# A change to a kernel

A Trainium2 kernel in Tile for eight cores. Each change is traced through the code before it is run; then its result is given, and at the end why.

## The inputs

From the reference program:

~~~python
D_MODEL = 1024
BATCH = 1
SEQ = 1024
DEPTH = 1
CHUNK = 64
MIX_WIDTH = D_MODEL
CONV_WIDTH = MIX_WIDTH // 2
RET_WIDTH = MIX_WIDTH - CONV_WIDTH
RET_HEADS = 4
RET_HEAD_DIM = RET_WIDTH // RET_HEADS
CONV_KERNEL = 31
D_FF = 4 * D_MODEL
ROPE_BASE = 10000.0
EPS = 1e-6
IN_WIDTH = 2 * CONV_WIDTH + 4 * RET_WIDTH
kernel_name = "hybrid_conv_retention_encoder"
_first_inputs = setup_float32
_narrow_inputs = setup_float32
_drawn_inputs = setup_float32
def setup_float32(seed: int = 0) -> dict:
    key = jax.random.key(0)
    ks = jax.random.split(key, 16)
    f32 = jnp.float32
    nrm = lambda k, shape, scale: jax.random.normal(k, shape, f32) * scale
    return {
        "x": nrm(ks[0], (BATCH, SEQ, D_MODEL), 1.0),
        "norm1_g": 1.0 + nrm(ks[1], (DEPTH, D_MODEL), 0.02),
        "w_in": nrm(ks[2], (DEPTH, D_MODEL, IN_WIDTH), D_MODEL ** -0.5),
        "conv_w": nrm(ks[3], (DEPTH, CONV_KERNEL, CONV_WIDTH), CONV_KERNEL ** -0.5),
        "conv_b": nrm(ks[4], (DEPTH, CONV_WIDTH), 0.02),
        "conv_ln_g": 1.0 + nrm(ks[5], (DEPTH, CONV_WIDTH), 0.02),
        "conv_ln_b": nrm(ks[6], (DEPTH, CONV_WIDTH), 0.02),
        "ret_norm_g": 1.0 + nrm(ks[7], (DEPTH, RET_WIDTH), 0.02),
        "w_out": nrm(ks[8], (DEPTH, MIX_WIDTH, D_MODEL), MIX_WIDTH ** -0.5),
        "norm2_g": 1.0 + nrm(ks[9], (DEPTH, D_MODEL), 0.02),
        "w_ff1": nrm(ks[10], (DEPTH, D_MODEL, D_FF), D_MODEL ** -0.5),
        "w_ff2": nrm(ks[11], (DEPTH, D_FF, D_MODEL), D_FF ** -0.5),
        "final_g": 1.0 + nrm(ks[12], (D_MODEL,), 0.02),
    }
def setup_float32(seed=0):
    import zlib
    import numpy as np
    out = dict(_first_inputs(seed))
    spreads = {}
    factors = {'norm1_g': 2.859,
     'conv_b': 15.958,
     'conv_ln_g': 46.488,
     'conv_ln_b': 52.475,
     'ret_norm_g': 20.415,
     'norm2_g': 10.484,
     'final_g': 8.263}
    for name, (base, spread) in spreads.items():
        noise = np.random.default_rng([zlib.crc32(name.encode()), seed]).standard_normal(out[name].shape)
        drawn = base * np.exp(spread * noise) if base else spread * noise
        out[name] = __import__('jax').numpy.asarray(drawn.astype(out[name].dtype))
    for name, factor in factors.items():
        out[name] = (out[name] * factor).astype(out[name].dtype)
    return out
def setup_float32(seed=0):
    out = dict(_narrow_inputs(seed))
    wider = {'conv_ln_g': 4.18, 'conv_ln_b': 3.82, 'ret_norm_g': 3.73, 'final_g': 3.23}
    for name, times in wider.items():
        mean = out[name].mean()
        out[name] = (mean + times * (out[name] - mean)).astype(out[name].dtype)
    return out
def setup_float32(seed=0):
    import zlib
    import numpy as np
    out = dict(_drawn_inputs(seed))
    spreads = {}
    factors = {}
    for name, (base, spread) in spreads.items():
        noise = np.random.default_rng([zlib.crc32(name.encode()), seed]).standard_normal(out[name].shape)
        drawn = base * np.exp(spread * noise) if base else spread * noise
        out[name] = __import__('jax').numpy.asarray(drawn.astype(out[name].dtype))
    for name, factor in factors.items():
        out[name] = (out[name] * factor).astype(out[name].dtype)
    return out
def setup_inputs():
    return {k: jnp.asarray(v).astype(jnp.bfloat16) for k, v in setup_float32(0).items()}
~~~

## The kernel

This version passes the check below. Lines that stand in the diff are not repeated here, as marked.

~~~python
import numpy as np
import ml_dtypes
import concourse.bass as bass
from concourse import mybir
from concourse.libnrt import (
    get_dma_mask_from_physical,
    logical_to_physical_core_id,
    PhysicalAddress,
)
BF = mybir.dt.bfloat16
F32 = mybir.dt.float32
ALU = mybir.AluOpType
ACTF = mybir.ActivationFunctionType
ENG = mybir.EngineType
EPS = 1e-6
S, D, H, HD = 1024, 1024, 4, 128
NT = 31
P = 128
FF_LOC = 2048
def input_shard_spec():
    return {
        "w_ff1": (None, None, "hbm"),
        "w_ff2": (None, "hbm", None),
    }
TA = 128 + 64 + 16 + 24 + 62
TB = 512 + 512 + 256
def _tables():
    pos = np.arange(S, dtype=np.float64)
    inv = 10000.0 ** (-np.arange(0, HD, 2, dtype=np.float64) / HD)
    ang = pos[:, None] * inv[None, :]
    lg = np.log(1.0 - np.exp2(-5.0 - np.arange(H, dtype=np.float64)))
    gq = np.exp(lg[None, :] * (pos[:, None] - 512.0))
    gk = np.exp(-lg[None, :] * (pos[:, None] - 512.0)) * HD ** -0.5
    j = np.arange(P)[:, None]
    i = np.arange(P)[None, :]
    ta = np.zeros((8, P, TA))
    tb = np.zeros((8, P, TB))
    for r in range(8):
        par = r % 2
        blocks = (r, r ^ 1)
        heads = (2 * par, 2 * par + 1)
        cs, sn = [], []
        for gt in (gk, gq):
            for b in blocks:
                rows = slice(b * P, (b + 1) * P)
                for h in heads:
                    cs.append(np.cos(ang[rows]) * gt[rows, h : h + 1])
                    sn.append(np.sin(ang[rows]) * gt[rows, h : h + 1])
        dm = []
        for h in heads:
            same = (j // 64) == (i // 64)
            dm.append(np.where(i >= j, 1.0, np.where(same, np.exp(2.0 * lg[h] * (j - i)), 0.0)))
        tb[r] = np.concatenate(cs + sn + dm, axis=1)
        mask = np.zeros((P, 16))
        for s in range(8):
            mask[:, s] = float(s % 2 == par and s // 2 < r // 2)
        mask[0:32, 8] = float(blocks[0] > 0)
        mask[32:64, 8] = float(blocks[1] > 0)
# ... lines 59 to 65 stand in the diff
        sel = np.zeros((P, 62))
        for a in range(2):
            for t in range(NT):
                sel[t * 4 + 2 * par + a, a * NT + t] = 0.5
        ta[r] = np.concatenate([np.eye(P), np.tile(np.eye(64), (2, 1)), mask, perm, sel], axis=1)
    f = ml_dtypes.bfloat16
    return ta.reshape(8 * P, TA).astype(f), tb.reshape(8 * P, TB).astype(f)
def _peer(arm, rank):
    base = arm.logical - arm.logical % 8
    phys = logical_to_physical_core_id(base + rank, arm.node_id_4, trn_type="TRN2")
    pa = PhysicalAddress.from_phys(phys % 128, node_id=arm.node_id_4)
    mask = get_dma_mask_from_physical(arm.pa.phys, pa.phys)
    return pa, mask
def kernel(tc, ins, outs):
    nc = tc.nc
    out = outs[0]
    V, A, G, T = nc.vector, nc.scalar, nc.gpsimd, nc.tensor
    MUL, ADD, SUB = ALU.mult, ALU.add, ALU.subtract
    groups = [list(range(8))]
    ta_np, tb_np = _tables()
    taba = nc.inline_tensor(ta_np, name="taba")
    tabb = nc.inline_tensor(tb_np, name="tabb")
    pid = nc.partition_id()
    par = pid % 2
    npar = (pid + 1) % 2
    row0 = pid * P
    prow0 = (pid // 2) * 256 + npar * P
    halo0 = ((pid + 7) % 8) * P + 96
    phalo0 = (((pid // 2) * 2 + npar + 7) % 8) * P + 96
    x = ins["x"]
    w_in = ins["w_in"][0]
    def gate(ins_, *after):
        for a in after:
            tc.add_manual_dep(
                ins_.ins,
                a.ins.name,
                mybir.DependencyInfo(mybir.DependencyClass.Sync, mybir.DependencyReason.DATA),
                reason="load after",
            )
    from contextlib import ExitStack
    with ExitStack() as es:
        es.enter_context(nc.allow_low_precision("bf16 matmul operands"))
        wp = es.enter_context(tc.tile_pool(name="wp", bufs=1))
        sp = es.enter_context(tc.tile_pool(name="sp", bufs=1))
        rp = es.enter_context(tc.tile_pool(name="rp", bufs=2))
        pm = es.enter_context(tc.tile_pool(name="pm", bufs=4, space=bass.MemoryType.PSUM))
        pt = es.enter_context(tc.tile_pool(name="pt", bufs=2, space=bass.MemoryType.PSUM))
        pc = es.enter_context(tc.tile_pool(name="pc", bufs=1, space=bass.MemoryType.PSUM))
        def bank(name):
            return pm.tile([P, 512], F32, name=name, tag="mm")
        def tbank(name):
            return pt.tile([P, 8, P], BF, name=name, tag="tp")
# ... lines 118 to 124 stand in the diff
        gat = S_([P, 8, D], "gat")
        es.enter_context(
            tc.manual_schedule(engines={ENG.PE, ENG.Activation, ENG.DVE, ENG.SP})
        )
        ca = S_([P, TA], "ca")
        cb = S_([P, TB], "cb")
# ... lines 131 to 137 stand in the diff
        wg = wp.tile([P, 8, 256], BF, name="wg")
        wag = wp.tile([P, 8, 2, 256], BF, name="wag", tag="wag")
        wo = wp.tile([P, 8, D], BF, name="wo")
        w1 = wp.tile([P, 8, FF_LOC], BF, name="w1")
        w2 = wp.tile([P, 16, D], BF, name="w2")
        ld = nc.sync.dma_start
        ld(out=xo[:, 0], in_=x[0, bass.ds(row0, P), :])
# ... lines 145 to 192 stand in the diff
            sems=7,
        ) as cc:
            s_state, s_c, s_r, s_h, s_f, s_g0, s_g1 = cc.sems
            def to_peer(dst, src, sem):
                for arm in tc.SwitchCoreId(engines=[ENG.Pool], n=128):
                    pa, mask = _peer(arm, (arm.logical % 8) ^ 1)
                    cc.remote_dma(dst, src, remote_sem=sem, pid=pa.pnc, routing_id=pa.rid, dma_engine_mask=mask)
                    cc.wait_inc(sem, mask.bit_count(), acquire=[dst])
            pwm = bank("pwm")
            for _ in range(7):
                T.matmul(pwm[:], zer[:, 0:P], zer[:], start=True, stop=True)
            tp1 = bank("tp1")
            T.matmul(tp1[:, 0:8], n1r[:], ident[0:8, 0:8], start=True, stop=True)
# ... lines 206 to 232 stand in the diff
                    w64[:, ct],
                    r64.unsqueeze(1).to_broadcast([P, NT, 64]),
                    wT[:, ct].unsqueeze(2).to_broadcast([P, NT, 64]),
                    MUL,
                )
            kq = S_([P, 8, P], "kq")
            rot = S_([P, 8, P], "rot")
            tA = S_([P, 8, P], "tA")
            tB = S_([P, 8, P], "tB")
            vb = S_([P, 4, P], "vb")
            def rotary(sl):
                q4 = kq[:, sl].rearrange("p h (t c) -> p h t c", t=2)
                a4 = tA[:, sl].rearrange("p h (t c) -> p h t c", t=2)
                b4 = tB[:, sl].rearrange("p h (t c) -> p h t c", t=2)
                o4 = rot[:, sl].rearrange("p h (t c) -> p h t c", t=2)
                c3, s3 = cosT[:, sl], sinT[:, sl]
                V.tensor_tensor(a4, q4, c3.unsqueeze(2).to_broadcast([P, 4, 2, 64]), MUL)
                V.tensor_tensor(b4[:, :, 0, :], q4[:, :, 1, :], s3, MUL)
                V.tensor_tensor(b4[:, :, 1, :], q4[:, :, 0, :], s3, MUL)
                V.tensor_tensor(o4[:, :, 0, :], a4[:, :, 0, :], b4[:, :, 0, :], SUB)
                V.tensor_tensor(o4[:, :, 1, :], a4[:, :, 1, :], b4[:, :, 1, :], ADD)
            def flat(ap):
                return ap.rearrange("p a c -> p (a c)")
            for b in range(2):
                pkv = bank("pkv")
                for k in range(8):
                    T.matmul(
                        pkv[:],
                        xg[:, k, b * 160 + 32 : b * 160 + 160],
                        wkv[:, k].rearrange("p t c -> p (t c)"),
# ... lines 263 to 285 stand in the diff
                    T.matmul(
                        pq[:, b * 256 : b * 256 + 256],
                        xg[:, k, b * 160 + 32 : b * 160 + 160],
                        wq[:, k, :],
                        start=k == 0,
# ... lines 291 to 297 stand in the diff
            for h in range(2):
                for b in range(2):
                    T.matmul(
                        pT[:, h * P : (h + 1) * P], rot[:, 2 * b + h, :], vb[:, 2 * b + h, :], start=b == 0, stop=b == 1
                    )
            for c in range(4):
                T.matmul(pS[:, c * P : (c + 1) * P], rot[:, c, :], vb[:, c, :], start=True, stop=True)
            st_mine = S_([P, 256], "st_mine")
            A.activation(st_mine[:], pT[:, 0:256], ACTF.Copy)
            inc_s = cc.remote_dma_broadcast_einops(
                sall[:], st_mine[:], remote_sem=s_state, repeat="R p f -> S p R f"
            )
            trig_s = cc.last_trigger
            cc.wait_inc(s_state, inc_s, acquire=[sall[:]])
            for a, base in ((2, 512), (3, 512), (0, 0), (1, 0)):
                off = (par if a % 2 == 0 else npar) * 256 + base
                d = ld(
                    out=wo[:, 2 * a : 2 * a + 2, :],
                    in_=ins["w_out"][0][bass.ds(off, 256), :].rearrange("(k p) c -> p k c", p=P),
                )
                gate(d, trig_s)
            w1s = ins["w_ff1"][0].rearrange("(k p) c -> p k c", p=P)
            w2s = ins["w_ff2"][0].rearrange("(k p) c -> p k c", p=P)
            for f in range(2):
                ld(out=w1[:, :, f * 512 : (f + 1) * 512], in_=w1s[:, :, f * 512 : (f + 1) * 512])
            mI = S_([P, 8, P], "mI")
            G.tensor_tensor(
                mI[:], ident.unsqueeze(1).to_broadcast([P, 8, P]), msk[:, 0:8].unsqueeze(2).to_broadcast([P, 8, P]), MUL
            )
# ... lines 327 to 343 stand in the diff
            qkT = S_([P, 8, P], "qkT")
            for ct in range(2):
                pag = [bank("pga"), bank("pgb")]
                for half in (1, 0):
                    for k in range(8):
                        T.matmul(
                            pag[half][:, 0:320],
                            wag[:, k, half, ct * P : (ct + 1) * P],
                            xg[:, k, :],
                            start=k == 0,
                            stop=k == 7,
                        )
# ... lines 356 to 368 stand in the diff
            for c in range(4):
                T.matmul(psc[:, c * P : (c + 1) * P], qkT[:, c, :], qkT[:, 4 + c, :], start=True, stop=True)
            sm = S_([P, 4, P], "sm")
            V.tensor_tensor(
                sm[:].rearrange("p (b h) c -> p b (h c)", b=2),
                psc[:].rearrange("p (b h c) -> p b (h c)", b=2, c=P),
                flat(dm).unsqueeze(1).to_broadcast([P, 2, 256]),
# ... lines 376 to 385 stand in the diff
                    for i in range(2):
                        jj = t % 2
                        last = T.matmul(
                            pcv[i][64 * jj : 64 * jj + 64, ct, :],
                            w64[64 * i : 64 * i + 64, ct, t, :],
                            h3[64 * i : 64 * i + 64, :, 2 + t : 2 + t + P],
                            start=t < 2,
                            stop=t >= NT - 2,
# ... lines 394 to 408 stand in the diff
                for k in range(8):
                    T.matmul(
                        pg[:, b * 256 : b * 256 + 256],
                        xg[:, k, b * 160 + 32 : b * 160 + 160],
                        wg[:, k, :],
                        start=k == 0,
# ... lines 415 to 421 stand in the diff
                hs = slice(c * P, (c + 1) * P)
                T.matmul(po[:, hs], sm[:, c, :], vb[:, c, :], start=True, stop=False)
# ... lines 424 to 463 stand in the diff
                    for a in range(len(kk)):
                        T.matmul(
                            pw[n][:],
                            src[:, a, :],
                            wo[:, kk[a], n * 512 : (n + 1) * 512],
# ... lines 469 to 508 stand in the diff
            th2 = tbank("th2")
            hT2 = S_([P, 8, P], "hT2")
            for n in range(2):
                ns = slice(n * 512, (n + 1) * 512)
# ... lines 513 to 524 stand in the diff
                d = ld(out=w2[:, 4 * f : 4 * f + 4], in_=w2s[:, 4 * f : 4 * f + 4])
                gate(d, ht_i)
            ld(out=fg[:], in_=ins["final_g"][:].unsqueeze(0).to_broadcast([P, D]))
            for n in range(2):
                ns = slice(n * 512, (n + 1) * 512)
                V.tensor_tensor(x2[:, ns], pw[n][:], xo[:, 0, ns], ADD)
            ss2 = S_([P, 1], "ss2", F32)
            r2 = S_([P, 1], "r2", F32)
            hid = wp.tile([P, 2, 16, P], BF, name="hid", tag="wkv")
            hidv = hid[:].rearrange("p b f c -> p f b c")
            src = (hT2, hpar)
            def relu2(dst, pf):
                rl = rp.tile([P, 512], BF, name="rl")
                A.activation(rl[:], pf[:], ACTF.Relu)
                return rl
            for b in range(2):
                pf = bank("pf")
                for f in range(4):
                    for k in range(8):
                        T.matmul(
                            pf[:, f * P : (f + 1) * P],
                            w1[:, k, f * P : (f + 1) * P],
                            src[b][:, k, :],
                            start=k == 0,
                            stop=k == 7,
                        )
                rl = rp.tile([P, 512], BF, name="rl")
                A.activation(rl[:], pf[:], ACTF.Relu)
                V.tensor_tensor(hid[:, b, 0:4, :].rearrange("p f c -> p (f c)"), rl[:], rl[:], MUL)
                if b == 0:
                    A.activation(junk[:], x2[:], ACTF.Square, scale=1.0 / 32, accum_out=ss2[:])
                    V.tensor_scalar(r2[:], ss2[:], EPS, None, ADD)
                    V.reciprocal(r2[:], r2[:])
            for f in range(4, 16):
                for b in range(2):
                    if f % 4 == 0 and b == 0:
                        pfs = [bank("pf"), bank("pf")]
                    for k in range(8):
                        T.matmul(
                            pfs[b][:, (f % 4) * P : (f % 4 + 1) * P],
                            w1[:, k, f * P : (f + 1) * P],
                            src[b][:, k, :],
                            start=k == 0,
                            stop=k == 7,
                        )
                if f % 4 == 3:
                    for b in range(2):
                        rl = rp.tile([P, 512], BF, name="rl")
                        A.activation(rl[:], pfs[b][:], ACTF.Relu)
                        V.tensor_tensor(
                            hid[:, b, f - 3 : f + 1, :].rearrange("p f c -> p (f c)"), rl[:], rl[:], MUL
                        )
            fsend = S_([P, D], "fsend", tag="mI")
            for n in range(2):
                pp = bank("pp")
                for f in range(16):
                    T.matmul(pp[:], hid[:, 1, f, :], w2[:, f, n * 512 : (n + 1) * 512], start=f == 0, stop=f == 15)
                A.activation(fsend[:, n * 512 : (n + 1) * 512], pp[:], ACTF.Copy)
# ... lines 583 to 601 stand in the diff
            for arm in tc.SwitchCoreId(engines=[ENG.Pool], n=128):
                r = arm.logical % 8
                pa, mask = _peer(arm, 0)
                tot = 0
                if r == 0:
                    base = arm.logical - arm.logical % 8
                    for o in range(8):
                        srcp = logical_to_physical_core_id(base + o, arm.node_id_4, trn_type="TRN2")
                        tot += get_dma_mask_from_physical(srcp % 128, arm.pa.phys).bit_count()
                for n in range(2):
                    cc.remote_dma(
                        gat[:, r, n * 512 : (n + 1) * 512],
                        fin[n][:],
                        remote_sem=(s_g0, s_g1)[n],
                        pid=pa.pnc,
                        routing_id=pa.rid,
                        dma_engine_mask=mask,
                    )
                if r == 0:
                    for n in range(2):
                        cc.wait_inc((s_g0, s_g1)[n], tot, acquire=[gat[:, :, n * 512 : (n + 1) * 512]])
            for n in range(2):
                ld(
                    out=out[0].rearrange("(r p) c -> p r c", p=P)[:, :, n * 512 : (n + 1) * 512],
                    in_=gat[:, :, n * 512 : (n + 1) * 512],
                )
~~~

## The check

Each version is built for the chip and then run in the instruction-level simulator with its race detector on. The run must end, and the outputs must be finite and agree with the reference within bounds. A version can fail by a data race, a semaphore race, a deadlock, NaN or inf, wrong values, a read of memory that it has not written, or a refusal by the build. The simulator fills memory that was never written with NaN and refuses most reads of bytes that still belong to an earlier tile. Tile gives a tile its slot at its first write; tiles of one tag take their slots in the order in which the code first writes them, while other ready work may be reordered; a deadlock over slots is found when the kernel is built.

## Change 1, to the kernel above

~~~diff
--- before.py
+++ after.py
@@ -59,7 +59,7 @@
         mask[:, 9] = par
         mask[:, 10] = 1 - par
         own = [2 * par, 2 * par + 1, 2 - 2 * par, 3 - 2 * par]
-        order = list(range(8)) + [8 + g * 4 + o for g in range(4) for o in own]
+        order = list(range(8)) + [8 + g * 4 + o for g in range(3) for o in own]
         perm = np.zeros((P, 24))
         for c, o in enumerate(order):
             perm[o, c] = 1.0
@@ -118,7 +118,7 @@
         def S_(shape, name, dt=BF, tag=None):
             return sp.tile(shape, dt, name=name, tag=tag or name)
         sall = S_([P, 8, 256], "sall")
-        crecv = S_([P, 2, P], "crecv")
+        crecv = S_([P, 256], "crecv")
         rrecv = S_([P, 2, P], "rrecv")
         hpar = S_([P, 8, P], "hpar")
         fpar = S_([P, D], "fpar")
@@ -131,7 +131,8 @@
         xo = S_([P, 2, D], "xo")
         xh = S_([64, D], "xh")
         n1r = S_([8, P], "n1r")
-        prow = S_([24, P], "prow")
+        prow = S_([20, P], "prow")
+        cbr = S_([1, 256], "cbr")
         cwr = S_([124, P], "cwr")
         wkv = wp.tile([P, 8, 2, 256], BF, name="wkv", tag="wkv")
         wq = wp.tile([P, 8, 256], BF, name="wq")
@@ -145,48 +146,49 @@
         nc.scalar.dma_start(out=ca[:], in_=taba[bass.ds(row0, P), :])
         nc.scalar.dma_start(out=n1r[:], in_=ins["norm1_g"].rearrange("o (a c) -> (o a) c", c=P))
         ld(out=xo[:, 1], in_=x[0, bass.ds(prow0, P), :])
-        nc.scalar.dma_start(out=cwr[:], in_=ins["conv_w"].rearrange("o t (a c) -> (o t a) c", c=P))
         wkv_src = w_in[:, 1536:2560].rearrange("(k p) (t c) -> p k t c", p=P, c=512)
-        for hf in range(2):
+        def wkv_load(hf):
             for t in range(2):
                 ld(out=wkv[:, 4 * hf : 4 * hf + 4, t], in_=wkv_src[:, 4 * hf : 4 * hf + 4, t, bass.ds(par * 256, 256)])
+        wkv_load(0)
+        ld(out=cwr[:], in_=ins["conv_w"].rearrange("o t (a c) -> (o t a) c", c=P))
+        wkv_load(1)
         ld(out=xh[0:32], in_=x[0, bass.ds(halo0, 32), :])
         ld(out=xh[32:64], in_=x[0, bass.ds(phalo0, 32), :])
         ld(out=cb[:], in_=tabb[bass.ds(row0, P), :])
         ld(out=wq[:], in_=w_in[:, 1024:1536].rearrange("(k p) c -> p k c", p=P)[:, :, bass.ds(par * 256, 256)])
         wag_src = w_in[:, 0:1024].rearrange("(k p) (t c) -> p k t c", p=P, c=512)
-        for t in range(2):
+        for t in (1, 0):
             ld(out=wag[:, :, t], in_=wag_src[:, :, t, bass.ds(par * 256, 256)])
-        for k, (nm, n) in enumerate(
-            [("norm2_g", 8), ("conv_b", 4), ("conv_ln_g", 4), ("conv_ln_b", 4), ("ret_norm_g", 4)]
-        ):
-            o = [0, 8, 12, 16, 20][k]
+        ld(out=wg[:], in_=w_in[:, 2560:3072].rearrange("(k p) c -> p k c", p=P)[:, :, bass.ds(par * 256, 256)])
+        for k, (nm, n) in enumerate([("norm2_g", 8), ("conv_ln_g", 4), ("conv_ln_b", 4), ("ret_norm_g", 4)]):
+            o = [0, 8, 12, 16][k]
             ld(out=prow[o : o + n, :], in_=ins[nm].rearrange("o (a c) -> (o a) c", c=P))
-        ld(out=wg[:], in_=w_in[:, 2560:3072].rearrange("(k p) c -> p k c", p=P)[:, :, bass.ds(par * 256, 256)])
+        ld(out=cbr[:], in_=ins["conv_b"][:, bass.ds(par * 256, 256)])
         cosT = cb[:, 0:512].rearrange("p (h c) -> p h c", c=64)
         sinT = cb[:, 512:1024].rearrange("p (h c) -> p h c", c=64)
         dm = cb[:, 1024:1280].rearrange("p (h c) -> p h c", c=P)
         ident = ca[:, 0:128]
         r64 = ca[:, 128:192]
         msk = ca[:, 192:208]
-        perm = ca[0:24, 208:232]
+        perm = ca[0:20, 208:228]
         selw = ca[0:124, 232:294]
         warm = S_([P, 1], "warm", F32)
         V.memset(warm[:], 0.0)
         A.activation(warm[:], warm[:], ACTF.Silu)
         zer = S_([P, 512], "zer")
         V.memset(zer[:], 0.0)
-        onec = S_([P, 1], "onec")
-        V.memset(onec[:], 1.0 / 512)
-        onesf = S_([P, P], "onesf", F32)
-        V.memset(onesf[:], 1.0)
+        ones1 = S_([1, P], "ones1")
+        V.memset(ones1[:], 1.0)
         mh = S_([P, 4], "mh", F32)
         V.memset(mh[:], -0.5)
-        V.memset(gat[:], 0.0)
+        V.memset(gat[:, 0:4], 0.0)
+        G.memset(gat[:, 4:8], 0.0)
         def rsq(dst, src, n=1):
-            p = dst.shape[0]
             G.tensor_scalar(dst, src, EPS, None, ADD)
-            G.tensor_tensor(dst, dst, mh[0:p, 0:n], ALU.pow)
+            G.tensor_tensor(dst, dst, mh[0 : dst.shape[0], 0:n], ALU.pow)
+        def sumsq(junk, src, scale, acc):
+            V.scalar_tensor_tensor(junk, src, scale, src, MUL, MUL, accum_out=acc)
         with tc.collective(
             replica_groups=groups,
             shared_outs=[sall[:], crecv[:], rrecv[:], hpar[:], fpar[:], gat[:]],
@@ -206,27 +208,40 @@
             g1 = S_([P, 8], "g1", F32)
             V.tensor_copy(g1[:], tp1[:, 0:8])
             xg = S_([P, 8, 320], "xg")
-            tx0 = tbank("tx0")
-            for k in range(8):
-                T.transpose(tx0[:, k, :], xo[:, 0, k * P : (k + 1) * P], ident)
-            for q in range(2):
-                ks = slice(4 * q, 4 * q + 4)
-                V.tensor_tensor(xg[:, ks, 32:160], tx0[:, ks, :], g1[:, ks].unsqueeze(2).to_broadcast([P, 4, P]), MUL)
+            xg4 = xg[:].rearrange("p k (b c) -> p k b c", b=2)
+            xs = S_([P, 2, D], "xs")
             ss1 = S_([P, 2], "ss1", F32)
+            r1 = S_([P, 2], "r1", F32)
             junk = S_([P, D], "junk")
+            junkv = S_([P, D], "junkv")
             A.activation(junk[:], xo[:, 0], ACTF.Square, scale=1.0 / 32, accum_out=ss1[:, 0:1])
-            T.matmul(tp1[:, 64:126], cwr[:], selw, start=True, stop=True)
+            rsq(r1[:, 0:1], ss1[:, 0:1])
+            sumsq(junkv[:], xo[:, 1], 1.0 / D, ss1[:, 1:2])
+            rsq(r1[:, 1:2], ss1[:, 1:2])
+            for b in range(2):
+                V.tensor_scalar(xs[:, b], xo[:, b], r1[:, b : b + 1], None, MUL)
+                tx = tbank("tx")
+                for k in range(8):
+                    T.transpose(tx[:, k, :], xs[:, b, k * P : (k + 1) * P], ident)
+                for q in range(2):
+                    ks = slice(4 * q, 4 * q + 4)
+                    if b and q:
+                        for k in range(4, 8):
+                            A.activation(xg4[:, k, b, 32:160], tx[:, k, :], ACTF.Copy, scale=g1[:, k : k + 1])
+                    else:
+                        V.tensor_tensor(
+                            xg4[:, ks, b, 32:160], tx[:, ks, :], g1[:, ks].unsqueeze(2).to_broadcast([P, 4, P]), MUL
+                        )
             mskf = S_([P, 16], "mskf", F32)
             V.tensor_copy(mskf[:], msk)
+            T.matmul(tp1[:, 64:126], cwr[:], selw, start=True, stop=True)
             wT = S_([P, 2, NT], "wT")
             V.tensor_copy(wT[:].rearrange("p a t -> p (a t)"), tp1[:, 64:126])
-            tx1 = tbank("tx1")
-            for k in range(8):
-                T.transpose(tx1[:, k, :], xo[:, 1, k * P : (k + 1) * P], ident)
-            V.tensor_tensor(xg[:, :, 192:320], tx1[:], g1[:].unsqueeze(2).to_broadcast([P, 8, P]), MUL)
-            A.activation(junk[:], xo[:, 1], ACTF.Square, scale=1.0 / 32, accum_out=ss1[:, 1:2])
-            r1 = S_([P, 2], "r1", F32)
-            rsq(r1[:], ss1[:], 2)
+            ssh = S_([64, 1], "ssh", F32)
+            A.activation(junk[0:64, :], xh[:], ACTF.Square, scale=1.0 / 32, accum_out=ssh[:])
+            rh = S_([64, 1], "rh", F32)
+            rsq(rh[:], ssh[:])
+            G.tensor_tensor(rh[:], rh[:], mskf[0:64, 8:9], MUL)
             w64 = S_([P, 2, NT, 64], "w64")
             for ct in range(2):
                 G.tensor_tensor(
@@ -263,23 +278,20 @@
                         start=k == 0,
                         stop=k == 7,
                     )
-                A.activation(flat(kq[:, 2 * b : 2 * b + 2]), pkv[:, 0:256], ACTF.Copy, scale=r1[:, b : b + 1])
-                V.tensor_scalar(flat(vb[:, 2 * b : 2 * b + 2]), pkv[:, 256:512], r1[:, b : b + 1], None, MUL)
+                A.activation(flat(kq[:, 2 * b : 2 * b + 2]), pkv[:, 0:256], ACTF.Copy)
+                V.tensor_copy(flat(vb[:, 2 * b : 2 * b + 2]), pkv[:, 256:512])
             rotary(slice(0, 4))
+            xhs = S_([64, D], "xhs")
+            V.tensor_scalar(xhs[:], xh[:], rh[:], None, MUL)
             th = tbank("th")
             for k in range(8):
-                T.transpose(th[:, k, 0:64], xh[:, k * P : (k + 1) * P], ident[0:64, 0:64])
+                T.transpose(th[:, k, 0:64], xhs[:, k * P : (k + 1) * P], ident[0:64, 0:64])
             V.tensor_tensor(
-                xg[:].rearrange("p k (b c) -> p k b c", b=2)[:, :, :, 0:32],
+                xg4[:, :, :, 0:32],
                 th[:, :, 0:64].rearrange("p k (b c) -> p k b c", b=2),
                 g1[:].unsqueeze(2).unsqueeze(3).to_broadcast([P, 8, 2, 32]),
                 MUL,
             )
-            ssh = S_([64, 1], "ssh", F32)
-            A.activation(junk[0:64, :], xh[:], ACTF.Square, scale=1.0 / 32, accum_out=ssh[:])
-            rh = S_([64, 1], "rh", F32)
-            rsq(rh[:], ssh[:])
-            G.tensor_tensor(rh[:], rh[:], mskf[0:64, 8:9], MUL)
             pq = bank("pq")
             for b in range(2):
                 for k in range(8):
@@ -291,7 +303,7 @@
                         stop=k == 7,
                     )
                 A.activation(
-                    flat(kq[:, 4 + 2 * b : 6 + 2 * b]), pq[:, b * 256 : b * 256 + 256], ACTF.Copy, scale=r1[:, b : b + 1]
+                    flat(kq[:, 4 + 2 * b : 6 + 2 * b]), pq[:, b * 256 : b * 256 + 256], ACTF.Copy
                 )
             pS = bank("pS")
             pT = bank("pT")
@@ -327,17 +339,6 @@
             rotary(slice(4, 8))
             sS = S_([P, 512], "sS")
             A.activation(sS[:], pS[:], ACTF.Copy)
-            dg = S_([P, 2, P], "dg", F32)
-            dgh = S_([64, 64], "dgh", F32)
-            for b in range(2):
-                V.tensor_scalar(dg[:, b], ident, r1[:, b : b + 1], None, MUL)
-            V.tensor_scalar(dgh[:], ident[0:64, 0:64], rh[:], None, MUL)
-            pr = bank("pr")
-            pr3 = pr[:, 0:320].rearrange("p (b c) -> p b c", b=2)
-            T.matmul(pr3[:, :, 32:160], onesf[:], dg[:], start=True, stop=True)
-            T.matmul(pr3[:, :, 0:32], onesf[0:64, :], dgh[:].rearrange("p (b c) -> p b c", b=2), start=True, stop=True)
-            rbc = S_([P, 320], "rbc", F32)
-            A.activation(rbc[:], pr[:, 0:320], ACTF.Copy)
             hT = S_([P, 2, 320], "hT")
             pcv = [pc.tile([P, 2, 256], F32, name=f"pcv{i}") for i in range(2)]
             tqk = tbank("tqk")
@@ -356,13 +357,9 @@
                 if ct == 0:
                     for h in range(8):
                         T.transpose(tqk[:, h, :], rot[:, h, :], ident)
-                gg = rp.tile([P, 320], BF, name="gg")
-                aa = rp.tile([P, 320], BF, name="aa")
                 tg = rp.tile([P, 320], BF, name="tg")
-                V.tensor_tensor(gg[:], pag[1][:, 0:320], rbc[:], MUL)
-                A.activation(tg[:], gg[:], ACTF.Tanh, scale=0.5)
-                V.tensor_tensor(aa[:], pag[0][:, 0:320], rbc[:], MUL)
-                V.scalar_tensor_tensor(hT[:, ct, :], tg[:], 1.0, aa[:], ADD, MUL)
+                A.activation(tg[:], pag[1][:, 0:320], ACTF.Tanh, scale=0.5)
+                V.scalar_tensor_tensor(hT[:, ct, :], tg[:], 1.0, pag[0][:, 0:320], ADD, MUL)
                 if ct == 0:
                     A.activation(flat(qkT[:]), flat(tqk[:]), ACTF.Copy)
             psc = bank("psc")
@@ -376,10 +373,10 @@
                 MUL,
             )
             tpar = bank("tpar")
-            T.matmul(tpar[:, 0:24], prow[:], perm, start=True, stop=True)
-            parc = S_([P, 24], "parc", F32)
-            V.tensor_copy(parc[:], tpar[:, 0:24])
-            g2, cb_, lng, lnb, rg = (parc[:, a:b] for a, b in ((0, 8), (8, 12), (12, 16), (16, 20), (20, 24)))
+            T.matmul(tpar[:, 0:20], prow[:], perm, start=True, stop=True)
+            parc = S_([P, 20], "parc", F32)
+            V.tensor_copy(parc[:], tpar[:, 0:20])
+            g2, lng, lnb, rg = (parc[:, a:b] for a, b in ((0, 8), (8, 12), (12, 16), (16, 20)))
             def taps(ct):
                 h3 = hT[:, ct].rearrange("p (b c) -> p b c", b=2)
                 for t in range(NT):
@@ -394,15 +391,6 @@
                             skip_group_check=True,
                         )
                 return last
-            taps(0)
-            pst0 = bank("pst0")
-            for r in range(8):
-                T.matmul(pst0[:, 0:256], mI[:, r, :], sall[:, r, :], start=r == 0, stop=r == 7)
-            st0 = S_([P, 2, 256], "st0")
-            for b in range(2):
-                V.scalar_tensor_tensor(
-                    st0[:, b], sS[:, 256 - b * 256 : 512 - b * 256], mskf[:, 9 + b : 10 + b], pst0[:, 0:256], MUL, ADD
-                )
             pg = bank("pg")
             gs = S_([P, 4, P], "gs")
             for b in range(2):
@@ -415,7 +403,15 @@
                         stop=k == 7,
                     )
                 A.activation(
-                    flat(gs[:, 2 * b : 2 * b + 2]), pg[:, b * 256 : b * 256 + 256], ACTF.Silu, scale=r1[:, b : b + 1]
+                    flat(gs[:, 2 * b : 2 * b + 2]), pg[:, b * 256 : b * 256 + 256], ACTF.Silu
+                )
+            pst0 = bank("pst0")
+            for r in range(8):
+                T.matmul(pst0[:, 0:256], mI[:, r, :], sall[:, r, :], start=r == 0, stop=r == 7)
+            st0 = S_([P, 2, 256], "st0")
+            for b in range(2):
+                V.scalar_tensor_tensor(
+                    st0[:, b], sS[:, 256 - b * 256 : 512 - b * 256], mskf[:, 9 + b : 10 + b], pst0[:, 0:256], MUL, ADD
                 )
             po = bank("po")
             for c in (2, 3, 0, 1):
@@ -424,40 +420,55 @@
                 T.matmul(po[:, hs], qkT[:, 4 + c, :], st0[:, c // 2, (c % 2) * P : (c % 2 + 1) * P], start=False, stop=True)
             sso = S_([P, 4], "sso", F32)
             for c in range(4):
-                A.activation(
-                    junk[:, 0:P], po[:, c * P : (c + 1) * P], ACTF.Square, scale=HD ** -0.5, accum_out=sso[:, c : c + 1]
-                )
+                pc_ = po[:, c * P : (c + 1) * P]
+                A.activation(junk[:, 0:P], pc_, ACTF.Square, scale=HD ** -0.5, accum_out=sso[:, c : c + 1])
             ro = S_([P, 4], "ro", F32)
             rsq(ro[:], sso[:], 4)
-            last_tap = taps(1)
+            taps(0)
             yr = S_([P, 4, P], "yr")
             for c in (2, 3, 0, 1):
                 V.scalar_tensor_tensor(yr[:, c, :], po[:, c * P : (c + 1) * P], ro[:, c : c + 1], gs[:, c, :], MUL, MUL)
             ty = tbank("ty")
             for c in (2, 3, 0, 1):
                 T.transpose(ty[:, c, :], yr[:, c, :], ident)
+            rsend = S_([P, 2, P], "rsend")
+            rown = S_([P, 2, P], "rown")
+            V.tensor_tensor(rsend[:], ty[:, 2:4, :], rg[:, 0:2].unsqueeze(2).to_broadcast([P, 2, P]), MUL)
+            to_peer(rrecv[:], rsend[:], s_r)
+            V.tensor_tensor(rown[:], ty[:, 0:2, :], rg[:, 0:2].unsqueeze(2).to_broadcast([P, 2, P]), MUL)
+            pcs = bank("pcs")
+            T.matmul(
+                pcs[:].rearrange("p (b c) -> p b c", b=2),
+                ones1[:],
+                cbr[:].unsqueeze(1).to_broadcast([1, 2, 256]),
+                start=True,
+                stop=False,
+                skip_group_check=True,
+            )
             cpar = S_([P, 2, 512], "cpar")
             A.activation(cpar[:, 0, :], pcv[0][:].rearrange("p a c -> p (a c)"), ACTF.Copy)
-            V.tensor_copy(cpar[:, 1, :], pcv[1][:].rearrange("p a c -> p (a c)"))
-            pcs = bank("pcs")
-            for i in range(2):
-                T.matmul(pcs[64 * i : 64 * i + 64, :], r64, cpar[:, i, :], start=True, stop=True, skip_group_check=True)
-            pcs4 = pcs[:].rearrange("p (a b c) -> p a b c", a=2, b=2)
-            csend = S_([P, 2, P], "csend")
-            cown = S_([P, 2, P], "cown")
-            A.activation(csend[:, 0], pcs4[:, 0, 1], ACTF.Identity, bias=cb_[:, 0:1])
-            V.tensor_scalar(csend[:, 1], pcs4[:, 1, 1], cb_[:, 1:2], None, ADD)
-            to_peer(crecv[:], csend[:], s_c)
-            A.activation(cown[:, 0], pcs4[:, 0, 0], ACTF.Identity, bias=cb_[:, 0:1])
-            V.tensor_scalar(cown[:, 1], pcs4[:, 1, 0], cb_[:, 1:2], None, ADD)
-            rsend = S_([P, 2, P], "rsend")
-            rown = S_([P, 2, P], "rown")
-            rs_i = V.tensor_tensor(rsend[:], ty[:, 2:4, :], rg[:, 0:2].unsqueeze(2).to_broadcast([P, 2, P]), MUL)
-            to_peer(rrecv[:], rsend[:], s_r)
+            cp_i = V.tensor_copy(cpar[:, 1, :], pcv[1][:].rearrange("p a c -> p (a c)"))
             for f in range(2, 4):
                 d = ld(out=w1[:, :, f * 512 : (f + 1) * 512], in_=w1s[:, :, f * 512 : (f + 1) * 512])
-                gate(d, rs_i)
-            V.tensor_tensor(rown[:], ty[:, 0:2, :], rg[:, 0:2].unsqueeze(2).to_broadcast([P, 2, P]), MUL)
+                gate(d, cp_i)
+            for b in (1, 0):
+                for ct in range(2):
+                    for i in range(2):
+                        o = b * 256 + ct * P + i * 64
+                        T.matmul(
+                            pcs[:, o : o + 64],
+                            cpar[:, i, ct * 256 + b * P : ct * 256 + b * P + P],
+                            r64,
+                            start=False,
+                            stop=True,
+                            skip_group_check=True,
+                        )
+            csend = S_([P, 256], "csend")
+            A.activation(csend[:], pcs[:, 256:512], ACTF.Copy)
+            to_peer(crecv[:], csend[:], s_c)
+            bst = S_([P, 2, 6], "bst", F32)
+            mv = S_([P, 2], "mv", F32)
+            V.bn_stats(bst[:, 0], pcs[:, 0:256])
             pw = [bank("pw0"), bank("pw1")]
             def wout(src, kk, start, stop):
                 for n in range(2):
@@ -469,40 +480,22 @@
                             start=start and a == 0,
                             stop=stop and a == len(kk) - 1,
                         )
-            csq = S_([P, 4, P], "csq")
-            V.tensor_tensor(csq[:, 0:2], cown[:], cown[:], MUL)
             wout(rown, (4, 5), True, False)
-            pst = bank("pst")
-            V.tensor_tensor(csq[:, 2:4], crecv[:], crecv[:], MUL)
-            for q in range(2):
-                for ct in range(4):
-                    src = csq[:, ct, :] if q else (cown[:, ct, :] if ct < 2 else crecv[:, ct - 2, :])
-                    T.matmul(pst[:, q : q + 1], src, onec[:], start=ct == 0, stop=ct == 3)
             wout(rrecv, (6, 7), False, False)
-            mom = S_([P, 4], "mom", F32)
-            V.tensor_copy(mom[:, 0:2], pst[:, 0:2])
-            V.tensor_tensor(mom[:, 2:3], mom[:, 0:1], mom[:, 0:1], MUL)
-            V.tensor_tensor(mom[:, 3:4], mom[:, 1:2], mom[:, 2:3], SUB)
-            V.tensor_scalar(mom[:, 3:4], mom[:, 3:4], 0.0, None, ALU.max)
+            V.bn_stats(bst[:, 1], crecv[:])
+            V.bn_aggr(mv[:], bst[:].rearrange("p a c -> p (a c)"))
             lrs = S_([P, 1], "lrs", F32)
-            rsq(lrs[:], mom[:, 3:4])
-            dl = S_([P, 2, P], "dl", F32)
-            V.tensor_scalar(dl[:, 0, :], ident, lrs[:], None, MUL)
-            V.tensor_scalar(dl[:, 1, :], dl[:, 0, :], mom[:, 0:1], None, MUL)
-            pl = bank("pl")
-            T.matmul(pl[:, 0:256], onesf[:], flat(dl[:]), start=True, stop=True)
-            zc = S_([P, 4, P], "zc", F32)
-            zb = S_([P, 4, P], "zb")
+            rsq(lrs[:], mv[:, 1:2])
+            zc = S_([P, 4, P], "zc")
+            V.tensor_scalar(flat(zc[:, 0:2]), pcs[:, 0:256], mv[:, 0:1], lrs[:], SUB, MUL)
+            V.tensor_scalar(flat(zc[:, 2:4]), crecv[:], mv[:, 0:1], lrs[:], SUB, MUL)
+            tz = tbank("tz")
             yTc = S_([P, 4, P], "yTc")
-            for hf in range(2):
-                hs = slice(2 * hf, 2 * hf + 2)
-                src = crecv if hf else cown
-                V.tensor_tensor(zc[:, hs], src[:], pl[:, 0:P].unsqueeze(1).to_broadcast([P, 2, P]), MUL)
-                V.tensor_tensor(zb[:, hs], zc[:, hs], pl[:, P : 2 * P].unsqueeze(1).to_broadcast([P, 2, P]), SUB)
-                for ct in range(2 * hf, 2 * hf + 2):
-                    A.activation(
-                        yTc[:, ct, :], zb[:, ct, :], ACTF.Silu, scale=lng[:, ct : ct + 1], bias=lnb[:, ct : ct + 1]
-                    )
+            for ct in range(4):
+                T.transpose(tz[:, ct, :], zc[:, ct, :], ident)
+                A.activation(
+                    yTc[:, ct, :], tz[:, ct, :], ACTF.Silu, scale=lng[:, ct : ct + 1], bias=lnb[:, ct : ct + 1]
+                )
             wout(yTc, (0, 1, 2, 3), False, True)
             x2b = S_([P, D], "x2b", tag="tA")
             x2 = S_([P, D], "x2", F32)
@@ -513,12 +506,16 @@
                 V.tensor_tensor(x2b[:, ns], pw[n][:], xo[:, 0, ns], ADD)
                 for k in range(4 * n, 4 * n + 4):
                     T.transpose(th2[:, k, :], x2b[:, k * P : (k + 1) * P], ident)
+            for n in range(2):
+                nv = 4 if n == 0 else 2
                 ht_i = V.tensor_tensor(
-                    hT2[:, 4 * n : 4 * n + 4, :],
-                    th2[:, 4 * n : 4 * n + 4, :],
-                    g2[:, 4 * n : 4 * n + 4].unsqueeze(2).to_broadcast([P, 4, P]),
+                    hT2[:, 4 * n : 4 * n + nv, :],
+                    th2[:, 4 * n : 4 * n + nv, :],
+                    g2[:, 4 * n : 4 * n + nv].unsqueeze(2).to_broadcast([P, nv, P]),
                     MUL,
                 )
+            for k in (6, 7):
+                A.activation(hT2[:, k, :], th2[:, k, :], ACTF.Copy, scale=g2[:, k : k + 1])
             to_peer(hpar[:], hT2[:], s_h)
             fg = S_([P, D], "fg")
             for f in range(4):
@@ -583,19 +580,21 @@
             to_peer(fpar[:], fsend[:], s_f)
             yp = wp.tile([P, 2, D], F32, name="yp", tag="wag")
             y, pre = yp[:, 0], yp[:, 1]
-            ss3 = S_([P, 2], "ss3", F32)
+            ss3 = S_([P, 3], "ss3", F32)
             V.scalar_tensor_tensor(pre, fpar[:], r2[:], x2[:], MUL, ADD)
-            for n in range(2):
-                ns = slice(n * 512, (n + 1) * 512)
+            for c, (n0, nn) in enumerate(((0, 512), (512, 256), (768, 256))):
+                ns = slice(n0, n0 + nn)
                 pp = bank("pp")
                 for f in range(16):
-                    T.matmul(pp[:], hid[:, 0, f, :], w2[:, f, ns], start=f == 0, stop=f == 15)
-                V.scalar_tensor_tensor(y[:, ns], pp[:], r2[:], pre[:, ns], MUL, ADD)
-                A.activation(junk[:, ns], y[:, ns], ACTF.Square, scale=1.0 / 32, accum_out=ss3[:, n : n + 1])
+                    T.matmul(pp[:, 0:nn], hid[:, 0, f, :], w2[:, f, ns], start=f == 0, stop=f == 15)
+                V.scalar_tensor_tensor(y[:, ns], pp[:, 0:nn], r2[:], pre[:, ns], MUL, ADD)
+                A.activation(junk[:, ns], y[:, ns], ACTF.Square, scale=1.0 / 32, accum_out=ss3[:, c : c + 1])
                 V.tensor_tensor(y[:, ns], y[:, ns], fg[:, ns], MUL)
+            e3 = S_([P, 1], "e3", F32)
             r3 = S_([P, 1], "r3", F32)
-            G.tensor_tensor(r3[:], ss3[:, 0:1], ss3[:, 1:2], ADD)
-            rsq(r3[:], r3[:])
+            V.scalar_tensor_tensor(e3[:], ss3[:, 0:1], EPS, ss3[:, 1:2], ADD, ADD)
+            G.tensor_tensor(r3[:], ss3[:, 2:3], e3[:], ADD)
+            G.tensor_tensor(r3[:], r3[:], mh[:, 0:1], ALU.pow)
             fin = [S_([P, 512], f"fin{n}", tag=("zer", "sm")[n]) for n in range(2)]
             V.tensor_scalar(fin[0][:], y[:, 0:512], r3[:], None, MUL)
             A.activation(fin[1][:], y[:, 512:1024], ACTF.Copy, scale=r3[:])
~~~

### Trace

1. The diff, in order.
   - `perm` drops to 20 columns.
   - `crecv` becomes [P,256], `prow` becomes [20,P], and `cbr` [1,256] is new.
   - Loads are reordered, with `conv_w` moved to the SP queue.
   - `onec` and `onesf` go and `ones1` arrives. The `gat` memset is split, and `sumsq` is added.
   - x is scaled by `r1` before the transposes (`xs`, bank tag "tp"), and the halo by `rh` (`xhs`). The later `scale=r1` factors, `rbc`, `dg`, `dgh` and bank `pr` go.
   - The gate reads `pag` directly.
   - `parc` is [P,20] and `cb_` goes.
   - The first `taps(0)` goes, `pst0` moves after `pg`, and `last_tap = taps(1)` becomes `taps(0)`.
   - `pcs` becomes position-major, seeded with the bias. LayerNorm uses `bn_stats`, `bn_aggr` and `tz`.
   - `hT2` is split 4+2+2 over two engines.
   - The last phase uses three column pieces, `ss3` [P,3] and `e3`.

2. Parameter permutation. `order` has 8 + 3*4 = 20 entries, so `perm[o, c]` fills rows and columns 0..19 of a 24-wide array. `TA` is unchanged at 128+64+16+24+62. `ca[0:20, 208:228]` covers those entries, and `selw` still starts at 232. `prow` is loaded at 0, 8, 12 and 16 with 8+4+4+4 rows, all 20. `parc` is sliced 0:8, 8:12, 12:16, 16:20. The indices agree.

3. Is every operand of the early scaling written first? `ss1[:,0:1]` comes from the ScalarE Square and `ss1[:,1:2]` from `sumsq`, whose scale 1.0/D equals (1/32) squared. `rsq` writes `r1` per column before `xs[:, b]` reads it. The `xg4` writes cover columns 32:160 of each block: b=0 with two VectorE writes, b=1 with k 0..3 on VectorE and k 4..7 on ScalarE. The halo columns 0:32 are written from `th`. `rh` reads `mskf`, which is copied a few lines above. `pkv` then needs no `r1`, since the scale is already in `xg`. This part is consistent.

4. The gate. `tg` takes Tanh of `pag[1]`, and `scalar_tensor_tensor` takes `tg` from SBUF and `pag[0]` from PSUM. The Trainium skill on PSUM allows VectorE one tensor input from there, and there is only one. Both `hT[:, 0, :]` and `hT[:, 1, :]` are written, for ct 0 and 1.

5. Now the convolution. Who writes `pcv`? The tiles are `pc.tile([P, 2, 256], F32)`, one 2 KiB bank each, and the only writer printed is inside `taps(ct)`: `pcv[i][64 * jj : 64 * jj + 64, ct, :]`. By hand for ct=0: t=0 gives jj=0 with start, writing partitions 0..63 of columns 0..255; t=1 gives jj=1 with start, writing partitions 64..127 of the same columns; t=2 (jj=0) and on accumulate; t=30 ends jj=0 and t=29 ends jj=1. So one call with ct=0 fills [P, 0, 0:256] of both tiles, and nothing of [P, 1, :].

6. Is there a call with ct=1? The old code had two: `taps(0)` before `pst0`, and `last_tap = taps(1)` after `rsq(ro[:], sso[:], 4)`. Both are removed. The new text adds one line, `taps(0)`, at the second place. From `return last` the printed hunks run on through `pg`, `pst0`, `po`, `sso`, `ro`, `taps(0)`, `yr`, `ty`, `rsend`, `rown` and `pcs` to `cpar`. The few unchanged lines between the hunks there are printed in the kernel: they are the `pg` matmuls and the first `po` matmul. None calls `taps(1)`. The `ct in range(2)` loop that fills `pag` stands before `def taps` and cannot call it.

7. Who reads the missing half? `A.activation(cpar[:, 0, :], pcv[0][:].rearrange("p a c -> p (a c)"), ACTF.Copy)` reads all 512 columns, 256..511 included, and `cp_i = V.tensor_copy(cpar[:, 1, :], pcv[1][:]...)` does the same for the second tile. Could another tile have left finite data there? Pool `pc` has bufs=1 and two names. With "mm" at 4 banks and "tp" at 2, the total is 8, so these two banks serve only `pcv0` and `pcv1`. Could `start` have zeroed the rest of the bank? The Trainium skill on PSUM says the first matmul of a group clears written-bits over the bank, not data, so the other columns hold whatever was there: here, the simulator's fill. Both copies therefore read 256 columns per partition that nothing wrote, on every schedule.

8. Does the data go on? The matmul with `o = b * 256 + ct * P + i * 64` reads `cpar[:, i, ct * 256 + b * P : ...]` for ct=1, which is that half. It would enter `pcs`, `csend`, `bn_stats`, `mv` and every row of the output. The first offending instruction is still the `cpar` copy.

9. The rest of the `pcs` step. The bias matmul covers all 512 columns and 128 partitions with `start=True`, and the 64-column matmuls with `start=False` then add onto set bits. `cbr` and `ones1` are written, both on one partition. Column c of a block is channel ct*128 + i*64 + m, which matches `cbr` order and the `lng` order. `bst` receives two sets of 256 columns, equal counts, before `bn_aggr`.

10. Slots of "mm" near here: `pg`, `pst0`, `po`, `pcs`, then `pw0` and `pw1` take the slots of `pg` and `pst0`, whose readers (`gs`, `st0`) stand earlier in code. `pf` takes `po`'s slot after `yr`. No cycle appears.

11. Tail. `ss3` columns 0, 1 and 2 are written for widths 512, 256 and 256; `e3` adds EPS once and `r3` adds the third column. `hT2` gets k 0..3, 4..5 and 6..7, all eight. `fin` reads complete `y`.

12. Weighing. One fault stands, and it holds on every schedule: the ct=1 half of both `pcv` tiles is read with no writer. The fill would be NaN, so a NaN report is the other way it could surface, but the cause met first is the read of unwritten PSUM. The forecast is a failure at the `cpar` copies.

Verdict before the run: it reads memory that it has not written, or goes out of bounds (chance of passing: 3 in 100).

### Result

The version read memory that it had not written, or went out of bounds.

~~~text
concourse.bass_interp.WorkerFailure: Worker process crashed during simulation: 1 (exit code 1), 2 (exit code 1), 3 (exit code 1), 4 (exit code 1), 5 (exit code 1), 6 (exit code 1), 7 (exit code 1), 8 (exit code 1)
Worker 1 raised RuntimeError: Attempt to read data for psum tensor pcv0_335 (id: 11) accessed memory that's partially uninitialized
(The other workers' errors are in this exception's `raised`, and on stderr.)
~~~

## Trying a fix

Steps 5 to 7 found this fault. The message's `pcv0_335` is `pcv[0]`; the partly uninitialized bytes are its `ct` 1 half, read into `cpar`. A repair must supply the dropped `taps(1)`, and placing it beside the moved `taps(0)` keeps the new order.

~~~diff
--- before.py
+++ after.py
@@ -426,4 +426,5 @@
             rsq(ro[:], sso[:], 4)
             taps(0)
+            taps(1)
             yr = S_([P, 4, P], "yr")
             for c in (2, 3, 0, 1):
~~~

Both halves of `pcv0` and `pcv1` are then written before the `cpar` copies. The second call's `start` clears written-bits only after the `ct` 0 sums are finished, so their data stays. No tile or slot is added. The remaining risk is a fault behind this read, in the new position-major `pcs`, the LayerNorm statistics or the order of the sends; their indices and channel order agree by hand. Chance of passing: 88 in 100.

The patched version passed the check.

The run confirms that one more call, `taps(1)`, is enough for the check. The outputs agreed with the reference, so the position-major `pcs`, the statistics and the order of the sends hold together in the simulator; the patched version was not run on a chip. The patch cures the fault and adds no wait beyond the calls' own reads and writes. It keeps every other line of the change, and no other printed place needs mending.

## Why change 1 failed

The deciding rule is that memory must be written before it is read, PSUM here; it comes from the stated check. Before the change the two calls, `taps(0)` and `taps(1)`, together covered every column that the copies into `cpar` read.

A chip would be harmed: the Trainium skill on PSUM says `first_mm` clears bits, not data, and that data persists across executes. The ct=1 half would be whatever the bank held before rather than the convolution, and it feeds `pcs`, `csend` and the LayerNorm (not run).

The trace in hindsight. The forecast was right. Steps 5 to 7 decided it and hold: the written half of `pcv`, the search for a second call, and the full-width read. The bank sum of 4, 2 and 2 holds too.

Step 6 covered left-out spans that the hunks' context and the kernel text together print, so it rests on no guess. Step 8 followed the data onward, but the run stopped at the read. The patched version keeps every other new line, and its pass settles in the simulator the doubts closed in steps 2 to 4 and 9 to 11.

To carry over. When a change moves, merges or drops calls that each fill one slice of a tile, in PSUM or in SBUF, list the slices still written and compare them with the extent of every later read.
